# A change to a kernel

A Trainium2 kernel in raw Bass. Each change is traced through the code before it is run; then its result is given, and at the end why.

## The inputs

From the reference program:

~~~python
D_MODEL = 1024
BATCH = 1
SEQ = 512
DEPTH = 1
GRID_W = 64
CTX_LEN = 256
EPS = 1e-6
MLA_HEADS = 8
MLA_NOPE = 64
MLA_ROPE = 32
MLA_V_HEAD = 64
MLA_Q_LORA = 384
MLA_KV_LORA = 256
MLA_WIDTH = MLA_HEADS * MLA_V_HEAD
MLA_SCALE = (MLA_NOPE + MLA_ROPE) ** -0.5
ROPE_AXIS_DIM = MLA_ROPE // 2
ROPE_THETA = 10000.0
Q_BLOCK = 128
GLA_HEADS = 4
GLA_HEAD_K = 128
GLA_HEAD_V = 128
GLA_KEY = GLA_HEADS * GLA_HEAD_K
GLA_VALUE = GLA_HEADS * GLA_HEAD_V
GLA_QSCALE = GLA_HEAD_K ** -0.5
GATE_RANK = 16
GATE_NORM = 16.0
GLA_CHUNK = 64
D_FF = 2816
CONV_W = 3
IN_SPLITS = (MLA_Q_LORA, MLA_KV_LORA, MLA_ROPE, GLA_KEY, GLA_KEY, GLA_VALUE, GLA_VALUE, 2 * GATE_RANK, 2 * D_MODEL)
IN_COLS = sum(IN_SPLITS)
DEPTH_2 = 4
N_MIXERS = 3
N_A = (DEPTH_2 + 2) // 3
N_B = (DEPTH_2 + 1) // 3
N_C = DEPTH_2 // 3
D_RNN = 1280
A_HEADS = 16
A_HEAD_DIM = D_RNN // A_HEADS
A_CONV = 4
LRU_C = 8.0
D_SGU = D_MODEL
SGU_CHUNK = 128
SGU_GROUPS = 8
SGU_GROUP_DIM = D_SGU // SGU_GROUPS
C_CONV = 3
def setup_inputs(seed=0):
    out = dict(first_inputs(seed))
    for name, value in second_inputs(seed + 1).items():
        if name != "x":
            out[name + "_2"] = value
    return out
def setup_inputs(seed=0):
    import zlib
    import numpy as np
    out = dict(_drawn_inputs(seed))
    spreads = {}
    factors = {'b_ada': 2.752,
     'norm1_g': 3.047,
     'q_norm_g': 8.0,
     'kv_norm_g': 7.597,
     'gla_b_decay': 6.361,
     'gla_norm_g': 6.332,
     'conv_b': 39.556,
     'a_gate_a_b_2': 3.757,
     'norm2_g': 7.045}
    for name, (base, spread) in spreads.items():
        noise = np.random.default_rng([zlib.crc32(name.encode()), seed]).standard_normal(out[name].shape)
        drawn = base * np.exp(spread * noise) if base else spread * noise
        out[name] = jnp.asarray(drawn.astype(out[name].dtype))
    for name, factor in factors.items():
        out[name] = (out[name] * factor).astype(out[name].dtype)
    return out
~~~

## The kernel

This version passes the check below. Parts that the changes do not touch are left out, as marked.

~~~python
from contextlib import ExitStack
import numpy as np
import concourse.bass as bass
from concourse import mybir
F32 = mybir.dt.float32
F32R = mybir.dt.float32r
ALU = mybir.AluOpType
ACT = mybir.ActivationFunctionType
AX = mybir.AxisListType
P = 128
D = 1024
KT = D // P
# ... lines 13 to 18 left out
SLOTS = 4
BANKS = 4
TP = 8
LAYERS = 4
RT = 1280 // P
HALF = RT // 2
FF2 = 4 * D // P
UG = FF2 // 8
# ... lines 27 to 38 stand in the diff
    if group + 3 < SG:
        SPATIAL_ORDER.append(("u", group + 3))
QL, KVL = 384 // P, 256 // P
HEADS, NOPE, ROPE = 8, 64, 32
QK = NOPE + ROPE
MLA_SCALE = float(QK) ** -0.5
# ... lines 45 to 47 left out
CHUNK = 64
# ... lines 49 to 68 left out
    at, n = {part: OUT_AHEAD + i for i, part in enumerate(AHEAD)}, OUT_KVNORM + 2
    for name, i, count in gla_order():
        at[name, i] = n
# ... lines 72 to 123 left out
def build(nc, io, names, upto=None, start_x=False):
    n_panels = io["weights"].shape[0]
    with ExitStack() as whole:
        def sem(name):
            return whole.enter_context(nc.semaphore(name))
        def sb(name, shape, dt=F32):
            return whole.enter_context(nc.sbuf_tensor(name, shape, dt))
# ... lines 131 to 134 left out
        w_hi = sb("w_hi", [P, SLOTS, TP * P], F32R)
        w_lo = sb("w_lo", [P, SLOTS, TP * P], F32R)
# ... lines 137 to 141 left out
        square_sum, root, rstd = (norms[:, 2 + i, :] for i in range(3))
# ... lines 143 to 145 left out
        def col(name, i=0):
            return table[:, names[name] + i:names[name] + i + 1]
# ... lines 148 to 152 left out
        overlay("rec", rec_x=([P, RT, T], F32), rec_hi=([P, RT, T], F32R), rec_lo=([P, RT, T], F32R),
                rec_a=([P, RT, T], F32), rec_u=([P, HALF, T], F32), rec_sq=([P, T], F32))
# ... lines 155 to 162 left out
        M = memory
        acc = whole.enter_context(nc.psum_tensor("acc", [P, BANKS, T], F32))
        stat = whole.enter_context(nc.psum_tensor("stat", [P, T], F32))
        side = whole.enter_context(nc.psum_tensor("side", [P, 3, T], F32))
# ... lines 167 to 170 left out
        out_made = sem("out_made")
        out_taken = [sem(f"out_taken{b}") for b in range(BANKS)]
# ... lines 173 to 179 left out
        root_made = sem("root_made")
        rstd_made = sem("rstd_made")
        hid_hi_made = sem("hid_hi_made")
        hid_lo_made = sem("hid_lo_made")
        rec_cl_exp = sem("rec_cl_exp")
        rec_cl_ln = sem("rec_cl_ln")
# ... lines 186 to 191 stand in the diff
        rec_tanh = sem("rec_tanh")
        rec_decay = sem("rec_decay")
        rec_ratio = sem("rec_ratio")
        rec_sqrt = sem("rec_sqrt")
        rec_b = sem("rec_b")
        rec_scan = sem("rec_scan")
# ... lines 198 to 210 left out
        sgu_hi_made = sem("sgu_hi_made")
        sgu_lo_made = sem("sgu_lo_made")
        cnv_zeroed = sem("cnv_zeroed")
        cnv_step = sem("cnv_step")
        cnv_y = sem("cnv_y")
        cnv_hi_made = sem("cnv_hi_made")
# ... lines 217 to 223 stand in the diff
        first_out = {}
        n = 0
        if not start_x:
            n = FIRST_OUTS
        for layer in range(LAYERS):
            first_out["mix", layer] = n
            n += (A_OUTS, B_OUTS, C_OUTS)[layer % 3]
            first_out["mlp", layer] = n
            n += M_OUTS
        last_norm = n
        CONSTS = 48
        NORM0 = 0 if start_x else FIRST_NORMS
        PE_NORMS = 0 if start_x else 2
        H_SKIP = 0
# ... lines 238 to 244 stand in the diff
            eng.wait_ge(out_made, turn.value(o + 1) if turn else o + 1)
        def wait_taken(eng, o, turn=None):
            v = o // BANKS + 1
            eng.wait_ge(out_taken[o % BANKS], turn.value(v, turn.rate // BANKS) if turn else v)
        def mix_down(layer):
            return first_out["mlp", layer] - KT
# ... lines 251 to 259 stand in the diff
            mod = fb("mod", [P, 6 * KT, 2])
            gain1 = fb("gain1", [P, 2, KT])
            gain2 = fb("gain2", [P, 2 * KT])
            products = fb("products", [P, 6 * KT, 2])
            identity = fb("identity", [P, P])
            rope = fb("rope", [P, T])
# ... lines 266 to 274 left out
            with ExitStack() as part:
                def fa(name, shape, dt=F32):
                    return part.enter_context(nc.sbuf_tensor(name, shape, dt))
                with ExitStack() as norm_part:
# ... lines 279 to 281 left out
                    norm_part.enter_context(nc.sbuf_tensor("ada_n_room", [P, 2, D], F32))
                    cvec = norm_part.enter_context(nc.sbuf_tensor("cvec", [P, D], F32))
                    norm_part.enter_context(nc.sbuf_tensor("mod_room", [P, D], F32))
# ... lines 285 to 305 left out
                with nc.sbuf_tensor("rope_q", [P, 2, T], F32) as rope_q:
# ... lines 307 to 312 left out
            with ExitStack() as part:
                om_hi = fa("om_hi", [P, 4, T], F32R)
                om_lo = fa("om_lo", [P, 4, T], F32R)
                with ExitStack() as att:
                    def ft(name, shape, dt=F32):
                        return att.enter_context(nc.sbuf_tensor(name, shape, dt))
# ... lines 319 to 461 left out
        def first_block_pe(pe, turn, next_tile, mm, begin_out, project, tile, norm_sum, skip_to_panel):
            def both(parts_a, parts_b, wa, wb, ready=None):
                a, b = begin_out(), begin_out()
                n = len(parts_a)
                for k in range(n):
# ... lines 467 to 475 left out
                    if k == n - 1:
                        ia.then_inc(out_made, 1)
                    ib = mm(b[:, 0:wb], w_lo[:, slot, cols], bh, False, k == n - 1)
                ib.then_inc(out_made, 1)
            h_parts = [(h_hi[:, k, :], h_lo[:, k, :]) for k in range(KT)]
# ... lines 481 to 489 left out
            def first_two():
                a, b = begin_out(), begin_out()
                pe.wait_ge(panel_made, 1)
                for k in range(KT + SECOND_LAG):
                    if k < KT:
# ... lines 495 to 499 left out
                        if k == KT - 1:
                            ins.then_inc(out_made, 1)
# ... lines 502 to 511 left out
                ins.then_inc(out_made, 1)
                tile[0] += 2 * TP
            pe.wait_ge(silu_made, 1)
            for j in range(KT):
                ada_block(j)
                if j == 1:
                    pe.wait_ge(summed, KT)
                    pe.matmul(stat[:, :], ones[:, :], square_sum[:, :], start=True, stop=True).then_inc(first_stat, 1)
# ... lines 520 to 526 left out
            for k in range(KT):
                pe.wait_ge(squared, KT + k + 1)
                pe.matmul(stat[:, 0:C], ones[:, :], ctx_squares[:, k, :], start=(k == 0), stop=(k == KT - 1)).then_inc(summed, 1)
# ... lines 530 to 535 left out
            outs = [begin_out() for _ in range(4)] + [side[:, 1, :], side[:, 2, :]]
            for k in range(KT):
# ... lines 538 to 541 left out
                for tb in range(KB):
                    hi, lo = (h_hi, h_lo) if tb < 4 else (hc_hi, hc_lo)
# ... lines 544 to 547 left out
                    if k == KT - 1 and tb < 4:
                        ins.then_inc(out_made, 1)
# ... lines 550 to 552 left out
            def token_sums(tiles, n, at):
# ... lines 554 to 558 left out
                ins.then_inc(out_made, 1)
# ... lines 560 to 562 left out
            def gla_part(name, i):
# ... lines 564 to 568 left out
                if name == "gate":
# ... lines 570 to 574 left out
                    for c0, c1 in ((0, T), (T, TC)):
                        out = begin_out()
                        pe.matmul(out[:, 0:c1 - c0], decay_w[rows, P * h:P * h + P], glow[rows, c0:c1], start=True,
                                  stop=True).then_inc(out_made, 1)
                if name == "turned":
# ... lines 580 to 582 left out
                    for b0, b1 in ((0, 4), (4, KB)):
# ... lines 584 to 586 left out
                        ins.then_inc(out_made, 1)
                if name == "intra":
# ... lines 589 to 593 left out
                    ins.then_inc(out_made, 1)
                if name == "added":
# ... lines 596 to 605 left out
                    ins.then_inc(out_made, 1)
# ... lines 607 to 611 left out
                if name == "sum":
# ... lines 613 to 616 left out
                    ins.then_inc(out_made, 1)
                if name == "spread":
                    pe.wait_ge(head_diag, i + 1)
                    out = begin_out()
                    pe.matmul(out[:, :], ones[:, :], square[:, i % 2, :], start=True, stop=True).then_inc(out_made, 1)
                if name == "keys":
                    pe.wait_ge(key_diag, 1)
                    for c0, c1 in ((0, T), (T, TC)):
                        out = begin_out()
                        pe.matmul(out[:, 0:c1 - c0], ones[:, :], key_spread[:, c0:c1], start=True, stop=True)\
                          .then_inc(out_made, 1)
# ... lines 628 to 663 left out
            for tb in range(KB):
# ... lines 665 to 671 left out
                ins.then_inc(out_made, 1)
            def scores(u):
                assert turn.out == out_scores(u)
                h, qb = unit_of(u)
                for c0, c1 in ((0, T), (T, TC)):
                    out = begin_out()
                    pe.matmul(out[:, 0:c1 - c0], q_t[0:QK, h, P * qb:P * qb + P], k_t[0:QK, h, c0:c1],
                              start=True, stop=True).then_inc(out_made, 1)
# ... lines 680 to 687 left out
            def values(group, blocks):
                pair, half = group // 2, group % 2
# ... lines 690 to 749 left out
        def first_block_act(act, feed):
# ... lines 751 to 864 left out
            def sum_decays(u):
                last = slice(CHUNK - 1, T, CHUNK) if u % 2 == 0 else slice(0, T, CHUNK)
# ... lines 867 to 955 left out
            def exps(u):
# ... lines 957 to 960 left out
                for i, (c0, c1) in enumerate(((0, T), (T, TC))):
                    act.activation(prob[:, u % 2, c0:c1], bank(o + i)[:, 0:c1 - c0], ACT.Exp, scale=score_scale[:, 0, qb:qb + 1],
                                   bias=att_stat[:, u % 2, 1:2], accum_out=att_stat[:, u % 2, 2 + i:3 + i])\
# ... lines 964 to 1001 left out
            def high(group, i):
# ... lines 1003 to 1027 left out
        def first_block_dve(dve, feed, feed_low):
# ... lines 1029 to 1036 left out
            def own(ins, s, count):
# ... lines 1038 to 1118 left out
            dve.tensor_copy(v_tok[:, 4, :], side[:, 1, :]).then_inc(side_taken, 1)
            dve.tensor_copy(v_tok[:, 5, :], side[:, 2, :]).then_inc(side_taken, 1)
# ... lines 1121 to 1166 left out
            def head_inverses(h):
                wait_taken(dve, OUT_GLA["sum", h])
# ... lines 1169 to 1314 left out
            for k in range(KT + 1):
# ... lines 1316 to 1320 left out
                if k:
                    dve.wait_ge(h_hi_made, 2 * KT + k)
                    dve.scalar_tensor_tensor(out=h_lo[:, k - 1, :], in0=spare_bank[(k - 1) % 2], scalar=mod[:, 3 * KT + k - 1, 0:1],
                                             in1=h_hi[:, k - 1, :].bitcast(F32), op0=ALU.add, op1=ALU.subtract).then_inc(h_lo_made, 1)
            def grid(ap):
                return ap.rearrange("p (r c) -> p r c", r=GRID_H)
            def convolved(o, j):
                src, conv = grid(bank(o)), grid(ff_conv[:, j % 2, :])
                wait_made(dve, o)
                link(dve.tensor_scalar(conv, src, col("conv_w", FF1 * 4 + j), col("conv_b", j), ALU.mult, ALU.add))
                around = [tap for tap in range(9) if tap != 4]
                for tap in around:
                    r, c = tap // 3 - 1, tap % 3 - 1
                    r0, r1, c0, c1 = max(0, -r), GRID_H - max(0, r), max(0, -c), GRID_W - max(0, c)
                    out = conv[:, r0:r1, c0:c1]
                    ins = dve.scalar_tensor_tensor(out=out, in0=src[:, r0 + r:r1 + r, c0 + c:c1 + c],
                                                   scalar=col("conv_w", FF1 * tap + j), in1=out, op0=ALU.mult, op1=ALU.add)
                    if tap != around[-1]:
                        link(ins)
                take(ins, o)
# ... lines 1341 to 1349 left out
            def up(group):
                first, n = out_ff_up(group), len(FF1_GROUPS[group])
# ... lines 1352 to 1360 left out
            def both_sums(k):
# ... lines 1362 to 1376 left out
                dve.scalar_tensor_tensor(out=h_lo[:, k, :], in0=x[:, k, :], scalar=gain2[:, KT + k:KT + k + 1],
                                         in1=h_hi[:, k, :].bitcast(F32), op0=ALU.mult, op1=ALU.subtract).then_inc(h_lo_made, 1)
# ... lines 1379 to 1390 left out
        def load_panel(eng, slot, panel):
            eng.dma_start(w_raw[:, slot, :], io["weights"][panel].rearrange("p t c -> p (t c)")).then_inc(raw_in[slot], 16)
# ... lines 1393 to 1420 left out
        def _(pool):
            half = TP * P // 2
            def high(slot):
                pool.tensor_scalar(w_hi[:, slot, 0:half], w_raw[:, slot, 0:half], 1.0, 1.0, ALU.mult, ALU.mult)
                pool.tensor_scalar(w_hi[:, slot, half:], w_raw[:, slot, half:], 1.0, 1.0, ALU.mult, ALU.mult).then_inc(hi_made, 1)
            def low_then_high(slot, made, landed, used):
# ... lines 1427 to 1433 left out
                pool.tensor_tensor(w_lo[:, slot, half:], w_raw[:, slot, half:], w_hi[:, slot, half:].bitcast(F32),
                                   ALU.subtract).then_inc(panel_made, 1)
# ... lines 1436 to 1441 left out
            first = SLOTS - 1
# ... lines 1443 to 1446 left out
            for n in range(first + SLOTS * turns, n_panels):
                last = n == n_panels - 1
                low_then_high(n % SLOTS, n + 1, None if last else 16 * ((n + 1) // SLOTS + 1), None if last else n + 2 - SLOTS)
        @block.tensor
        def _(pe):
# ... lines 1452 to 1455 left out
            def next_tile():
                t = tile[0]
                tile[0] += 1
                slot = t // TP % SLOTS
                if t % TP == 0:
                    pe.wait_ge(panel_made, turn.value(t // TP + 1))
                    pending[0] = t >= TP
                return slot, slice(P * (t % TP), P * (t % TP) + P)
            def mm(out, lhs, rhs, start, stop, group=False):
                ins = pe.matmul(out, lhs, rhs, start=start, stop=stop, skip_group_check=group)
                if pending[0]:
                    ins.then_inc(panel_used, 1)
                    pending[0] = False
                return ins
# ... lines 1470 to 1472 left out
            def begin_out():
                o = turn.out
                turn.out += 1
                if o >= BANKS:
                    v = o // BANKS
                    pe.wait_ge(out_taken[o % BANKS], turn.value(v, turn.rate // BANKS))
                return bank(o)
            def project(parts, ready=None):
                out = begin_out()
                for k, (hi, lo) in enumerate(parts):
                    slot, cols = next_tile()
                    if ready:
                        ready(k)
                    last = k == len(parts) - 1
                    mm(out, w_hi[:, slot, cols], hi, k == 0, False)
                    mm(out, w_hi[:, slot, cols], lo, False, False)
                    ins = mm(out, w_lo[:, slot, cols], hi, False, last)
                ins.then_inc(out_made, 1)
            h_parts = [(h_hi[:, k, :], h_lo[:, k, :]) for k in range(KT)]
            def down_in_two(parts, ready):
                outs = []
                for ks in (range(0, HALF), range(HALF, len(parts))):
                    for i in range(BANKS):
                        if ks[0] == 0:
                            outs.append(begin_out())
                        out = outs[i]
                        for k in ks:
                            slot, cols = next_tile()
                            if i == 0:
                                ready(k)
                            hi, lo = parts[k]
                            last = k == len(parts) - 1
                            mm(out, w_hi[:, slot, cols], hi, k == 0, False)
                            mm(out, w_hi[:, slot, cols], lo, False, False)
                            ins = mm(out, w_lo[:, slot, cols], hi, False, last)
                        if last:
                            ins.then_inc(out_made, 1)
                for _ in range(BANKS, KT):
                    project(parts)
            def norm_sum(norm):
                pe.wait_ge(summed, KT * (norm + 1))
                if norm:
                    pe.wait_ge(root_made, norm)
                pe.matmul(stat[:, :], ones[:, :], square_sum[:, :], start=True, stop=True).then_inc(stat_made, 1)
# ... lines 1517 to 1534 stand in the diff
                down_in_two([(M["rec_hi"][:, k, :], M["rec_lo"][:, k, :]) for k in range(RT)],
                            lambda k: wait_taken(pe, rec_y_out(inst, k)))
            def spatial(norm):
                for half in range(2):
                    outs = []
                    for k in range(KT):
                        if k % 2 == 0:
                            slot, _ = next_tile()
                            tile[0] += TP - 1
                        if half == 0 and k == KT - 1:
                            pe.wait_ge(rstd_made, norm + 1)
                            for tb in range(4):
                                ins = pe.matmul(side[:, 0, tb:tb + 1], rstd[0:1, P * tb:P * tb + P], ones[0:1, 0:1],
                                                start=True, stop=True)
                            ins.then_inc(sgu_col, 1)
                        if half == 0:
                            pe.wait_ge(h_lo_made, KT * norm + k + 1 - H_SKIP)
                        if half == 0 and k == KT // 2:
                            norm_sum(norm)
                        cols = slice(512 * (k % 2), 512 * (k % 2) + 512)
                        for tb in range(4):
# ... lines 1556 to 1561 left out
                            if k == KT - 1:
                                ins.then_inc(out_made, 1)
                pe.wait_ge(sgu_masked, 1)
                for kind, g in SPATIAL_ORDER:
# ... lines 1566 to 1574 left out
                    ins.then_inc(out_made, 1)
# ... lines 1576 to 1595 left out
            def mlp(layer, norm):
# ... lines 1597 to 1600 left out
                for group in range(1, UG + 1):
# ... lines 1602 to 1604 left out
                    half = (group - 1) % 2
# ... lines 1606 to 1618 left out
        def _(act):
            def feed(k, norm, gain, x_ready, h_free):
# ... lines 1621 to 1624 left out
                if gain is not None:
                    if k == 0 and h_free:
                        wait_made(act, h_free - 1)
                    act.activation(h_hi[:, k, :], x[:, k, :], ACT.Copy, scale=col(*gain_at(gain, k))).then_inc(h_hi_made, 1)
            def norm_root(norm):
                act.wait_ge(stat_made, norm + 1 - PE_NORMS)
                if norm:
                    act.wait_ge(rstd_made, norm)
                act.activation(root[:, :], stat[:, :], ACT.Sqrt, bias=col("eps_eps" if norm == NORM0 else "eps"), scale=1.0 / D)\
                   .then_inc(root_made, 1)
            def recurrent(inst, layer, norm):
# ... lines 1636 to 1657 stand in the diff
                            act.activation(M["rec_u"][:, i, :], a, ACT.Tanh, scale=rec_cl[:, 2, m:m + 1]).then_inc(rec_tanh, 1)
                            act.activation(decay_square()[i], a, ACT.Exp, scale=rec_cl[:, 0, m:m + 1]).then_inc(rec_tanh, 1)
                        if i:
                            a = M["rec_a"][:, done - RT * inst + i - 1, :]
                            m = cl + done - RT * inst + i - 1
                            act.wait_ge(rec_tanh, 2 * (done + i))
                            act.activation(a, a, ACT.Exp, scale=rec_cl[:, 3, m:m + 1]).then_inc(rec_decay, 1)
                def roots(done, part):
                    for i in part:
                        act.wait_ge(rec_ratio, done + i + 1)
                        act.activation(s_at[i], M["rec_u"][:, i, :], ACT.Sqrt).then_inc(rec_sqrt, 1)
                def gelu(o, m):
                    act.wait_ge(rec_gated, RT * inst + m + 1)
                    act.activation(bank(o), bank(o), ACT.Gelu_apprx_tanh).then_inc(rec_gelu, 1)
                def y_high(o, m):
                    act.wait_ge(rec_y, RT * inst + m + 1)
                    act.activation(M["rec_hi"][:, m, :], bank(o), ACT.Copy).then_inc(rec_hi_made, 1)
                norm_root(norm)
                if inst == 0:
                    act.wait_ge(own_stat, 1)
                    act.activation(square[:, 1, :], side[:, 0, :], ACT.Sqrt, bias=col("eps"), scale=1.0 / D).then_inc(own_root, 1)
# ... lines 1679 to 1700 stand in the diff
                gelu(o + 1, 1)
                y_high(o, 0)
                y_high(o + 1, 1)
                roots(first + HALF, range(HALF))
                gelu(o + 2, 2)
                for m in range(3, RT + 1):
                    if m < RT:
                        gelu(o + m, m)
                    y_high(o + m - 1, m - 1)
            def spatial(layer, norm):
                o = first_out["mix", layer]
# ... lines 1712 to 1715 left out
                for half in range(2):
                    for tb in range(4):
                        wait_made(act, o)
                        act.activation(M["sgu_v"][:, tb, 512 * half:512 * half + 512], bank(o), ACT.Gelu_apprx_tanh,
                                       scale=M["sgu_stat"][:, 0, tb:tb + 1]).then_inc(out_taken[o % BANKS], 1)
# ... lines 1721 to 1730 left out
                for i, (kind, m) in enumerate(SPATIAL_ORDER):
# ... lines 1732 to 1736 left out
                    act.activation(M["sgu_hi"][:, m, :], M["sgu_y"][:, m % 2, :], ACT.Copy).then_inc(sgu_hi_made, 1)
            def short_conv(layer, norm):
                norm_root(norm)
                for m in range(KT):
                    act.wait_ge(cnv_y, m + 1)
                    act.activation(M["cnv_hi"][:, m, :], M["cnv_c"][:, m % 2, :], ACT.Copy).then_inc(cnv_hi_made, 1)
# ... lines 1743 to 1773 left out
            for layer in range(LAYERS)[:upto]:
# ... lines 1775 to 1781 left out
                last = layer == len(range(LAYERS)[:upto]) - 1
                for k in range(KT):
                    feed(k, norm, None if last else ("norm_mix", layer + 1), lambda k: wait_taken(act, o + k), o)
            norm_root(norm)
        @block.vector
        def _(dve):
# ... lines 1788 to 1797 left out
            def feed_low(k, norm, gain):
                name, layer = gain
                dve.wait_ge(h_hi_made, KT * norm + k + 1 - H_SKIP)
                dve.scalar_tensor_tensor(out=h_lo[:, k, :], in0=x[:, k, :], scalar=col(name, KT * layer + k),
                                         in1=h_hi[:, k, :].bitcast(F32), op0=ALU.mult, op1=ALU.subtract).then_inc(h_lo_made, 1)
            def norm_rstd(norm):
                dve.wait_ge(root_made, norm + 1)
                dve.reciprocal(rstd[:, :], root[:, :]).then_inc(rstd_made, 1)
                dve.wait_ge(rstd_made, norm + 1)
            def add_to_x(o, k, turn=None):
                wait_made(dve, o, turn)
                tile = x[:, k, :] if turn is None else x[:, bass.ds(turn.it * SLOTS + k, 1), :].rearrange("p a t -> p (a t)")
                dve.tensor_tensor(tile, bank(o), tile, ALU.add).then_inc(out_taken[o % BANKS], 1)
            def taken(o, turn=None):
                wait_taken(dve, o, turn)
            def split_low(lo, whole_, hi, made_sem):
                dve.tensor_tensor(lo, whole_, hi.bitcast(F32), ALU.subtract).then_inc(made_sem, 1)
            def recurrent(inst, layer, norm):
                o = first_out["mix", layer]
                norm_rstd(norm)
                first = RT * inst
                s_at = scan_input()
# ... lines 1820 to 1830 stand in the diff
                        if back == 0:
                            dve.tensor_scalar(acc_, xr, tap, col("a_conv_b", first + m), ALU.mult, ALU.add).then_inc(rec_tap, 1)
                        else:
# ... lines 1834 to 1845 stand in the diff
                       .then_inc(out_taken[o % BANKS], 1)
                def ratio(done, i):
                    dve.wait_ge(rec_tanh, 2 * (done + i + 1))
                    dve.scalar_tensor_tensor(out=M["rec_u"][:, i, :], in0=decay_square()[i], scalar=1.0,
                                             in1=M["rec_u"][:, i, :], op0=ALU.add, op1=ALU.mult).then_inc(rec_ratio, 1)
# ... lines 1851 to 1857 stand in the diff
                    dve.tensor_tensor_scan(M["rec_x"][:, m, :], M["rec_a"][:, m, :], s_at[i], 0.0, ALU.mult, ALU.add)\
                       .then_inc(rec_scan, 1)
                def gated(o, m):
                    dve.wait_ge(rec_gelu, first + m + 1)
                    dve.wait_ge(rec_scan, first + m + 1)
                    dve.tensor_tensor(bank(o), bank(o), M["rec_x"][:, m, :], ALU.mult).then_inc(rec_y, 1)
                def first_norm(i):
                    if i == 0:
                        dve.wait_ge(own_root, 1)
                        dve.reciprocal(square[:, 1, :], square[:, 1, :]).then_inc(own_rstd, 1)
                        dve.wait_ge(own_rstd, 1)
                    for k in range(2 * i - 2, 2 * i):
                        if 0 <= k < KT:
# ... lines 1871 to 1908 stand in the diff
                scaled_bank(o, rec_gated)
                ratio(first + HALF, 2)
                ratio(first + HALF, 3)
                scaled_bank(o + 1, rec_gated)
                ratio(first + HALF, 4)
                for m in range(2):
# ... lines 1915 to 1917 left out
                scaled_bank(o + 2, rec_gated)
                scanned(first + HALF, 0, gates[1])
                scanned(first + HALF, 1, gates[1])
                scaled_bank(o + 3, rec_gated)
                scanned(first + HALF, 2, gates[1])
                gated(o + 2, 2)
                scanned(first + HALF, 3, gates[1])
                y_low(o + 2, 2)
                scaled_bank(o + 4, rec_gated)
# ... lines 1927 to 1939 left out
            def spatial(layer, norm):
# ... lines 1941 to 1947 left out
                dve.tensor_copy(M["sgu_stat"][:, 0, :], side[:, 0, 0:4]).then_inc(sgu_col_taken, 1)
# ... lines 1949 to 1955 left out
                for kind, g in SPATIAL_ORDER:
                    if kind == "u":
                        wait_made(dve, o)
                        dve.tensor_tensor(M["sgu_u"][:, g, :], bank(o), rstd[:, :], ALU.mult).then_inc(out_taken[o % BANKS], 1)
# ... lines 1960 to 1969 left out
                    ins.then_inc(out_taken[o % BANKS], 1)
# ... lines 1971 to 1978 left out
            def short_conv(layer, norm):
# ... lines 1980 to 1983 left out
                for m in range(KT):
# ... lines 1985 to 1989 left out
                    dve.tensor_tensor(g, bank(o), rstd[:, :], ALU.mult).then_inc(out_taken[o % BANKS], 1)
                    taken(o)
                    wait_made(dve, o + 1)
                    dve.tensor_tensor(xv, bank(o + 1), rstd[:, :], ALU.mult).then_inc(out_taken[(o + 1) % BANKS], 1)
# ... lines 1994 to 2004 left out
                    dve.tensor_tensor(b, bank(o + 2), rstd[:, :], ALU.mult).then_inc(out_taken[(o + 2) % BANKS], 1)
# ... lines 2006 to 2013 left out
            def hidden(o, j, half, made, turn=None):
# ... lines 2015 to 2017 left out
                dve.scalar_tensor_tensor(out=M["relu"][:, o % 4, :], in0=bank(o), scalar=0.0, in1=rstd[:, :],
                                         op0=ALU.max, op1=ALU.mult).then_inc(out_taken[o % BANKS], 1)
                dve.wait_ge(hid_hi_made, turn.value(made + 1) if turn else made + 1)
                if turn is None:
                    hi, lo = M["hid_hi"][:, half, j, :], M["hid_lo"][:, half, j, :]
                else:
                    hi, lo = (M[n][:, half, bass.ds(turn.it * SLOTS + j, 1), :].rearrange("p a t -> p (a t)")
# ... lines 2025 to 2065 left out
            for layer in range(LAYERS)[:upto]:
# ... lines 2067 to 2072 left out
                last = layer == len(range(LAYERS)[:upto]) - 1
                add_and_feed(o, norm, None if last else ("norm_mix", layer + 1))
            norm_rstd(norm)
            for k in range(KT):
                dve.scalar_tensor_tensor(out=x[:, k, :], in0=x[:, k, :], scalar=col("last_g", k), in1=rstd[:, :],
# ... lines 2078 to 2080 left out
def packed(tiles):
    n = len(tiles)
    pad = -n % TP
    if pad:
        tiles = np.concatenate([tiles, np.zeros((pad, P, P), tiles.dtype)])
    return tiles.reshape(-1, TP, P, P).transpose(0, 2, 1, 3)
# ... lines 2087 to 2093 stand in the diff
        c0, c1 = max(80 * h, P * m), min(80 * h + 80, P * m + P)
# ... lines 2095 to 2100 stand in the diff
    return np.concatenate([panels_by_column(w, *part) for part in order])
def second_block_panels(g):
    out = []
    for layer in range(LAYERS):
        kind, j = layer % 3, layer // 3
# ... lines 2106 to 2116 stand in the diff
        elif kind == 1:
            w_in, w_out = g["b_w_in_2"][j], g["b_w_out_2"][j]
            for half in range(2):
                for k in range(0, KT, 2):
                    out.append(packed(moving(w_in, k, 2, D + 512 * half, 512)))
            for m in range(KT):
                out.append(packed(panels_by_column(w_in, 0, KT, m)))
            out.append(packed(down_tiles(w_out, KT)))
        else:
            w_in, w_out = g["c_w_in_2"][j], g["c_w_out_2"][j]
            for m in range(KT):
                for part in (1, 2, 0):
                    out.append(packed(panels_by_column(w_in, 0, KT, KT * part + m)))
            for m in range(KT):
                out.append(packed(panels_by_column(w_out, 0, KT, m)))
        w1, w2 = g["mlp_w1_2"][layer], g["mlp_w2_2"][layer]
        up = [packed(panels_by_column(w1, 0, KT, m)) for m in range(FF2)]
# ... lines 2134 to 2150 left out
def second_constants(g):
    w_s, bias = g["b_w_s_2"][0], g["b_s_bias_2"][0]
# ... lines 2153 to 2160 left out
    out, at = {}, 0
# ... lines 2162 to 2179 left out
    out.append(packed(np.concatenate([panels_by_column(uq, 0, QL, m) for m in range(HEADS)])))
    ukv = g["w_ukv"][0].reshape(KVL * P, HEADS, 2, 64)
    uk, uv = (ukv[:, :, i].reshape(KVL * P, HEADS * 64) for i in range(2))
    out.append(packed(np.concatenate([panels_by_column(uk, 0, KVL, m) for m in range(HEADS // 2)])))
# ... lines 2184 to 2186 left out
        out.append(packed(np.concatenate([panels_by_column(g[n][0], 0, 4, m) for n in ("w_br_mla", "w_br_gla")])))
# ... lines 2188 to 2207 left out
def first_constants(g):
# ... lines 2209 to 2217 left out
    same = s // CHUNK == c // CHUNK
# ... lines 2219 to 2222 left out
    tiles = lambda a: np.asarray(a).T.reshape(KT, P, -1).transpose(1, 0, 2)
    return {
        "x": tiles(g["x"][0]), "ctx": tiles(g["ctx"][0]),
        "identity": np.eye(P, dtype=np.float32), "rope": rope,
        "rope_q": np.stack([np.tile(rope[r:r + ROPE], (4, 1)) for r in (64, 96)], 1), "decay_w": decay_w,
# ... lines 2228 to 2237 left out
    columns = first_table(g) | second_table(g)
# ... lines 2239 to 2254 left out
~~~

## The check

Each version is built for the chip and then run in the instruction-level simulator with its race detector on. The run must end, and the outputs must be finite and agree with the reference within bounds. A version can fail by a data race, a semaphore race, a deadlock, NaN or inf, wrong values, a read of memory that it has not written, or a refusal by the build. The simulator fills memory that was never written with NaN and refuses most reads of bytes that still belong to an earlier tile.

## Change 1, to the kernel above

~~~diff
--- before.py
+++ after.py
@@ -27,12 +27,11 @@
 A_TAPS = 4
 C_TAPS = 3
 SG = 8
-def block_diagonal_inputs(m):
-    first = (P * m // 80) * 80
-    last = ((P * m + P - 1) // 80 + 1) * 80 - 1
-    return list(range(first // P, last // P + 1))
-BD = [block_diagonal_inputs(m) for m in range(RT)]
-BD_HALF_PANELS = -(-2 * sum(len(BD[m]) for m in range(HALF)) // TP)
+GATE_PART = P // 2
+GATE_BEGUN = [("a", m) for m in range(HALF)] + [("x", m) for m in range(HALF)]
+GATE_STEPS = [("a", 0, "own"), ("a", 1, "own"), ("a", 0, "shared"), ("a", 2, "own"), ("a", 1, "shared"), ("a", 3, "own"),
+              ("a", 2, "shared"), ("x", 0, "own"), ("a", 4, "own"), ("a", 3, "shared"), ("x", 1, "own"), ("x", 0, "shared"),
+              ("x", 2, "own"), ("x", 1, "shared"), ("x", 3, "own"), ("x", 2, "shared"), ("x", 4, "own"), ("x", 3, "shared")]
 SPATIAL_ORDER = [("u", m) for m in range(3)]
 for group in range(SG):
     SPATIAL_ORDER.append(("mixed", group))
@@ -186,6 +185,8 @@
         rec_cl_made = sem("rec_cl_made")
         rec_tap = sem("rec_tap")
         rec_conv = sem("rec_conv")
+        rec_last_made = sem("rec_last_made")
+        rec_last_taken = sem("rec_last_taken")
         rec_hi_made = sem("rec_hi_made")
         rec_ig = sem("rec_ig")
         rec_xi_made = sem("rec_xi_made")
@@ -217,7 +218,7 @@
         cnv_lo_made = sem("cnv_lo_made")
         scaled = sem("scaled")
         result_out = sem("result_out")
-        A_OUTS = 2 * (HALF + 2 * HALF + HALF) + KT
+        A_OUTS = 2 * (HALF - 1 + 2 * HALF) + RT + KT
         B_OUTS = 8 + KT + KT + KT
         C_OUTS = 3 * KT + KT
         M_OUTS = FF2 + UG * KT
@@ -238,7 +239,7 @@
         def bank(o):
             return acc[:, o % BANKS, :]
         def scan_input():
-            return [side[:, 0, :], side[:, 1, :], side[:, 2, :], stat[:, :], M["rec_u"][:, 4, :]]
+            return [side[:, 2, :], side[:, 1, :], side[:, 0, :], stat[:, :], M["rec_u"][:, 4, :]]
         def decay_square():
             return scan_input()[0:4] + [M["rec_sq"][:, :]]
         def wait_made(eng, o, turn=None):
@@ -251,9 +252,16 @@
         def mlp_down(layer):
             return first_out["mlp", layer] + M_OUTS - KT
         def rec_x_out(inst, m):
-            return first_out["mix", 3 * inst] + m + 2 * HALF * (m // HALF)
+            return first_out["mix", 3 * inst] + m + (2 * HALF - 1) * (m // HALF)
+        def conv_bank(inst, m):
+            return side[:, 2, :] if m % HALF == HALF - 1 else bank(rec_x_out(inst, m))
+        def wait_conv_taken(eng, inst, m):
+            if m % HALF == HALF - 1:
+                eng.wait_ge(rec_last_taken, 2 * inst + m // HALF + 1)
+            else:
+                wait_taken(eng, rec_x_out(inst, m))
         def rec_y_out(inst, m):
-            return first_out["mix", 3 * inst] + 6 * HALF + m
+            return first_out["mix", 3 * inst] + 2 * (3 * HALF - 1) + m
         with ExitStack() as first:
             def fb(name, shape, dt=F32):
                 return first.enter_context(nc.sbuf_tensor(name, shape, dt))
@@ -1517,18 +1525,57 @@
             def ready_h(norm):
                 return lambda k: pe.wait_ge(h_lo_made, KT * norm + k + 1 - H_SKIP)
             def recurrent(inst, norm):
+                rec = [(M["rec_hi"][:, k, :], M["rec_lo"][:, k, :]) for k in range(RT)]
+                def last_conv(half):
+                    if half:
+                        pe.wait_ge(rec_scan, RT * inst + 1)
+                    out = side[:, 2, :]
+                    for k, (hi, lo) in enumerate(h_parts):
+                        slot, cols = next_tile()
+                        mm(out, w_hi[:, slot, cols], hi, k == 0, False)
+                        mm(out, w_hi[:, slot, cols], lo, False, False)
+                        ins = mm(out, w_lo[:, slot, cols], hi, False, k == KT - 1)
+                    ins.then_inc(rec_last_made, 1)
+                def gate_products(half):
+                    outs = {}
+                    begun = iter(GATE_BEGUN)
+                    for gate, i, kind in GATE_STEPS:
+                        slot, cols = next_tile()
+                        m = HALF * half + i
+                        if kind == "own":
+                            while (gate, i) not in outs:
+                                outs[next(begun)] = begin_out()
+                            wait_conv_taken(pe, inst, m)
+                            hi, lo = rec[m]
+                            mm(outs[gate, i], w_hi[:, slot, cols], hi, True, False)
+                            mm(outs[gate, i], w_hi[:, slot, cols], lo, False, False)
+                            mm(outs[gate, i], w_lo[:, slot, cols], hi, False, False)
+                            continue
+                        ends = i + 1 == HALF - 1
+                        wait_conv_taken(pe, inst, m + 1)
+                        low, high = slice(0, GATE_PART), slice(GATE_PART, P)
+                        here, there = outs[gate, i], outs[gate, i + 1]
+                        (up_hi, up_lo), (own_hi, own_lo) = rec[m + 1], rec[m]
+                        mm(here, w_hi[low, slot, cols], up_hi[low, :], False, False)
+                        mm(there, w_hi[high, slot, cols], own_hi[high, :], False, False)
+                        mm(here, w_hi[low, slot, cols], up_lo[low, :], False, False)
+                        mm(there, w_hi[high, slot, cols], own_lo[high, :], False, False)
+                        mm(here, w_lo[low, slot, cols], up_hi[low, :], False, True).then_inc(out_made, 1)
+                        ins = mm(there, w_lo[high, slot, cols], own_hi[high, :], False, ends)
+                        if ends:
+                            ins.then_inc(out_made, 1)
                 for half in range(2):
                     for m in range(HALF):
+                        if m == HALF - 1:
+                            last_conv(half)
+                            continue
                         project(h_parts, ready_h(norm) if half == 0 and m == 0 else None)
                         if half == 0 and m == 0:
                             norm_sum(norm)
                             if inst == 0:
                                 pe.wait_ge(own_summed, KT)
                                 pe.matmul(side[:, 0, :], ones[:, :], square[:, 0, :], start=True, stop=True).then_inc(own_stat, 1)
-                    for m in range(HALF * half, HALF * half + HALF):
-                        for gate in range(2):
-                            project([(M["rec_hi"][:, k, :], M["rec_lo"][:, k, :]) for k in BD[m]],
-                                    lambda i, m=m: wait_taken(pe, rec_x_out(inst, BD[m][i])))
+                    gate_products(half)
                     skip_to_panel()
                 for m in range(RT):
                     project(h_parts)
@@ -1636,22 +1683,26 @@
                 o = first_out["mix", layer]
                 cl = RT * inst
                 s_at = scan_input()
-                def conv_high(o, m):
+                def conv_high(m):
                     act.wait_ge(rec_conv, RT * inst + m + 1)
-                    act.activation(bank(o), M["rec_x"][:, m, :], ACT.Copy)
+                    act.activation(conv_bank(inst, m), M["rec_x"][:, m, :], ACT.Copy)
                     act.activation(M["rec_hi"][:, m, :], M["rec_x"][:, m, :], ACT.Copy).then_inc(rec_hi_made, 1)
-                def gates(o, m):
-                    wait_made(act, o)
-                    act.activation(M["rec_a"][:, m, :], bank(o), ACT.Sigmoid,
-                                   bias=col("a_gate_a_b", RT * inst + m)).then_inc(out_taken[o % BANKS], 1)
-                    wait_made(act, o + 1)
-                    act.activation(bank(o + 1), bank(o + 1), ACT.Sigmoid,
-                                   bias=col("a_gate_x_b", RT * inst + m)).then_inc(rec_ig, 1)
+                def gates(o, half):
+                    for i in range(HALF):
+                        m = HALF * half + i
+                        wait_made(act, o + i)
+                        act.activation(M["rec_a"][:, m, :], bank(o + i), ACT.Sigmoid,
+                                       bias=col("a_gate_a_b", RT * inst + m)).then_inc(out_taken[(o + i) % BANKS], 1)
+                    for i in range(HALF):
+                        m, x_o = HALF * half + i, o + HALF + i
+                        wait_made(act, x_o)
+                        act.activation(bank(x_o), bank(x_o), ACT.Sigmoid,
+                                       bias=col("a_gate_x_b", RT * inst + m)).then_inc(rec_ig, 1)
                 def decays(done, gate_o):
                     for i in range(HALF + 1):
                         if i < HALF:
                             a = M["rec_a"][:, done - RT * inst + i, :]
-                            wait_taken(act, gate_o + 2 * i)
+                            wait_taken(act, gate_o + i)
                             if i == 0 and done:
                                 act.wait_ge(rec_scan, done)
                             m = cl + done - RT * inst + i
@@ -1679,22 +1730,20 @@
                     act.wait_ge(own_root, 1)
                 first = RT * inst
                 for m in range(HALF):
-                    conv_high(o + m, m)
-                o += HALF
+                    conv_high(m)
+                o += HALF - 1
                 act.wait_ge(rec_cl_made, 3)
-                for i in range(HALF):
-                    gates(o + 2 * i, i)
+                gates(o, 0)
                 decays(first, o)
                 o += 2 * HALF
-                conv_high(o, HALF)
+                conv_high(HALF)
                 roots(first, range(0, 3))
-                conv_high(o + 1, HALF + 1)
+                conv_high(HALF + 1)
                 roots(first, range(3, HALF))
                 for i in range(2, HALF):
-                    conv_high(o + i, HALF + i)
-                o += HALF
-                for i in range(HALF):
-                    gates(o + 2 * i, HALF + i)
+                    conv_high(HALF + i)
+                o += HALF - 1
+                gates(o, 1)
                 decays(first + HALF, o)
                 o += 2 * HALF
                 gelu(o, 0)
@@ -1820,11 +1869,15 @@
                 def scaled_bank(o, made_sem):
                     wait_made(dve, o)
                     dve.tensor_tensor(bank(o), bank(o), rstd[:, :], ALU.mult).then_inc(made_sem, 1)
-                def convolved(o, m):
-                    xr, acc_ = bank(o), M["rec_x"][:, m, :]
+                def convolved(m):
+                    xr, acc_ = conv_bank(inst, m), M["rec_x"][:, m, :]
                     w = [col("a_conv_w", (A_TAPS * inst + j) * RT + m) for j in range(A_TAPS)]
                     n0 = A_TAPS * (first + m)
-                    scaled_bank(o, rec_tap)
+                    if m % HALF == HALF - 1:
+                        dve.wait_ge(rec_last_made, 2 * inst + m // HALF + 1)
+                    else:
+                        wait_made(dve, rec_x_out(inst, m))
+                    dve.tensor_tensor(xr, xr, rstd[:, :], ALU.mult).then_inc(rec_tap, 1)
                     for back in range(A_TAPS):
                         tap = w[A_TAPS - 1 - back]
                         dve.wait_ge(rec_tap, n0 + back + 1)
@@ -1834,12 +1887,13 @@
                             dve.scalar_tensor_tensor(out=acc_[:, back:], in0=xr[:, 0:T - back], scalar=tap, in1=acc_[:, back:],
                                                      op0=ALU.mult, op1=ALU.add)\
                                .then_inc(rec_conv if back == A_TAPS - 1 else rec_tap, 1)
-                def low(o, m, hi_count):
-                    dve.wait_ge(rec_hi_made, hi_count)
-                    dve.tensor_tensor(M["rec_lo"][:, m, :], bank(o), M["rec_hi"][:, m, :].bitcast(F32), ALU.subtract)\
-                       .then_inc(out_taken[o % BANKS], 1)
-                def conv_low(o, m):
-                    low(o, m, 2 * first + m + 1)
+                def conv_low(m):
+                    dve.wait_ge(rec_hi_made, 2 * first + m + 1)
+                    ins = dve.tensor_tensor(M["rec_lo"][:, m, :], conv_bank(inst, m), M["rec_hi"][:, m, :].bitcast(F32), ALU.subtract)
+                    if m % HALF == HALF - 1:
+                        ins.then_inc(rec_last_taken, 1)
+                    else:
+                        ins.then_inc(out_taken[rec_x_out(inst, m) % BANKS], 1)
                 def inner(o, m):
                     dve.wait_ge(rec_ig, first + m + 1)
                     dve.tensor_tensor(M["rec_x"][:, m, :], bank(o), M["rec_x"][:, m, :], ALU.mult)\
@@ -1851,7 +1905,7 @@
                 def scanned(done, i, gate_o):
                     m = done - first + i
                     dve.wait_ge(rec_sqrt, done + i + 1)
-                    taken(gate_o + 2 * i + 1)
+                    taken(gate_o + HALF + i)
                     dve.tensor_tensor(s_at[i], s_at[i], M["rec_x"][:, m, :], ALU.mult).then_inc(rec_b, 1)
                     dve.wait_ge(rec_b, done + i + 1)
                     dve.wait_ge(rec_decay, done + i + 1)
@@ -1871,38 +1925,41 @@
                             dve.scalar_tensor_tensor(out=x[:, k, :], in0=x[:, k, :], scalar=col("final1", k), in1=square[:, 1, :],
                                                      op0=ALU.mult, op1=ALU.mult).then_inc(x_normed, 1)
                 def y_low(o, m):
-                    low(o, m, 2 * first + RT + m + 1)
+                    dve.wait_ge(rec_hi_made, 2 * first + RT + m + 1)
+                    dve.tensor_tensor(M["rec_lo"][:, m, :], bank(o), M["rec_hi"][:, m, :].bitcast(F32), ALU.subtract)\
+                       .then_inc(out_taken[o % BANKS], 1)
                 for m in range(HALF):
                     if m == HALF - 1:
-                        conv_low(o + m - 1, m - 1)
-                    convolved(o + m, m)
+                        conv_low(m - 1)
+                    convolved(m)
                     if 0 < m < HALF - 1:
-                        conv_low(o + m - 1, m - 1)
-                conv_low(o + HALF - 1, HALF - 1)
-                o += HALF
-                gates = [o, o + 3 * HALF]
+                        conv_low(m - 1)
+                conv_low(HALF - 1)
+                o += HALF - 1
+                gates = [o, o + 3 * HALF - 1]
                 for i in range(HALF):
-                    inner(o + 2 * i + 1, i)
+                    inner(o + HALF + i, i)
                 o += 2 * HALF
-                convolved(o, HALF)
+                convolved(HALF)
                 for i in range(3):
                     ratio(first, i)
-                conv_low(o, HALF)
-                convolved(o + 1, HALF + 1)
+                conv_low(HALF)
+                convolved(HALF + 1)
                 for i in range(3, HALF):
                     ratio(first, i)
-                conv_low(o + 1, HALF + 1)
-                for i in range(2, HALF):
-                    if i == HALF - 1:
-                        conv_low(o + i - 1, HALF + i - 1)
-                    convolved(o + i, HALF + i)
-                    if 2 < i < HALF - 1:
-                        conv_low(o + i - 1, HALF + i - 1)
-                conv_low(o + HALF - 1, 2 * HALF - 1)
-                o += HALF
+                conv_low(HALF + 1)
+                convolved(HALF + 2)
+                scanned(first, 0, gates[0])
+                conv_low(HALF + 2)
+                convolved(HALF + 3)
+                conv_low(HALF + 3)
+                convolved(HALF + 4)
+                conv_low(HALF + 4)
+                o += HALF - 1
+                for i in range(1, HALF):
+                    scanned(first, i, gates[0])
                 for i in range(HALF):
-                    inner(o + 2 * i + 1, HALF + i)
-                    scanned(first, i, gates[0])
+                    inner(o + HALF + i, HALF + i)
                 o += 2 * HALF
                 ratio(first + HALF, 0)
                 ratio(first + HALF, 1)
@@ -2087,7 +2144,7 @@
 def moving(w, k0, kt, c0, cols):
     part = w[P * k0:P * (k0 + kt), c0:c0 + cols]
     return part.reshape(kt, P, cols // P, P).transpose(0, 2, 1, 3).reshape(-1, P, P)
-def block_diagonal(gate_w, m, k):
+def gate_part(gate_w, m, k):
     tile = np.zeros((P, P), gate_w.dtype)
     for h in range(gate_w.shape[0]):
         r0, r1 = max(80 * h, P * k), min(80 * h + 80, P * k + P)
@@ -2095,6 +2152,11 @@
         if r0 < r1 and c0 < c1:
             tile[r0 - P * k:r1 - P * k, c0 - P * m:c1 - P * m] = gate_w[h, r0 - 80 * h:r1 - 80 * h, c0 - 80 * h:c1 - 80 * h]
     return tile
+def gate_tile(gate_w, m, kind):
+    if kind == "own":
+        return gate_part(gate_w, m, m)
+    below, above = gate_part(gate_w, m, m + 1), gate_part(gate_w, m + 1, m)
+    return np.concatenate([below[:GATE_PART], above[GATE_PART:]])
 def down_tiles(w, kt):
     order = [(k0, k1 - k0, m) for k0, k1 in ((0, HALF), (HALF, kt)) for m in range(BANKS)]
     order += [(0, kt, m) for m in range(BANKS, KT)]
@@ -2106,11 +2168,10 @@
         if kind == 0:
             w_in, w_out = g["a_w_in_2"][j], g["a_w_out_2"][j]
             for half in range(2):
-                ms = range(HALF * half, HALF * half + HALF)
-                for m in ms:
+                for m in range(HALF * half, HALF * half + HALF):
                     out.append(packed(panels_by_column(w_in, 0, KT, RT + m)))
-                tiles = [block_diagonal(g[n][j], m, k) for m in ms for n in ("a_gate_a_w_2", "a_gate_x_w_2") for k in BD[m]]
-                out.append(packed(np.stack(tiles)))
+                out.append(packed(np.stack([gate_tile(g[f"a_gate_{gate}_w_2"][j], HALF * half + i, kind)
+                                            for gate, i, kind in GATE_STEPS])))
             for m in range(RT):
                 out.append(packed(panels_by_column(w_in, 0, KT, m)))
             out.append(packed(down_tiles(w_out, RT)))
~~~

### Trace

1. The hunks in order.
   - Constants: `BD` and `BD_HALF_PANELS` go. `GATE_PART` = 64, `GATE_BEGUN` and 18 `GATE_STEPS` arrive.
   - Semaphores `rec_last_made` and `rec_last_taken` are added, and `A_OUTS` changes.
   - `scan_input` swaps side banks 0 and 2. New index helpers appear, and the y offset changes.
   - PE: `last_conv` into `side[:, 2, :]`, and `gate_products` with 64-row matmuls.
   - ACT: `conv_high(m)`; `gates` takes all a, then all x; `decays` waits on `gate_o + i`.
   - DVE: `convolved`, `conv_low`, `scanned`, `y_low`, and the order of the scans.
   - Host: `gate_tile` and the packing of 18 tiles per half.

2. Is any nonzero gate weight lost by the 64-row cut? Heads are 80 wide. Half 0 covers 640 = 8·80 columns, so no head crosses the halves. At 128, head 80..159 gives above rows 80..127 and below rows 0..31. At 256, head 240..319 gives above rows 112..127 and below rows 0..63. At 384, head 320..399 gives above rows 64..127 and below rows 0..15. At 512, head 480..559 gives above rows 96..127 and below rows 0..47. All "below" rows are under 64 and all "above" rows are at least 64. `gate_part(gate_w, m, m + 1)` has inputs of tile m+1 and outputs of tile m. This matches `mm(here, w_hi[low...], up_hi[low, :])`, and `above` matches `there` with `own_hi[high, :]`. Half 1 repeats this at 640.

3. Do panels and tiles agree? Each half has five groups of 8 tiles, of which `last_conv` takes the fifth, then 18 tiles padded to 24. `skip_to_panel` closes the gap, and the host packs the same order from the same `GATE_STEPS`. The old count was 26 tiles, 4 panels; the new one is 3. The uses of `BD_HALF_PANELS`, if any, would be in lines left out; none is printed.

4. Output numbers, with base b. PE half 0 takes conv b..b+3, a gates b+4..b+8, x gates b+9..b+13. Half 1 takes conv b+14..b+17, a b+18..b+22, x b+23..b+27; y starts at b+28. `rec_x_out(inst, 5)` = b+5+9 = b+14, and `rec_y_out` = b+2·14. ACT's o runs b+4, b+14, b+18, b+28. DVE has `gates = [b+4, b+4+14]`, then the same sums. `A_OUTS` = 2·14+10+8 = 46. The old 48 was a multiple of 4 and 46 is not. Does that break a bank rule? The printed users take `o % BANKS` and `o // BANKS`, and `down_in_two` begins four successive outs, so four distinct banks result at any offset.

5. Gate steps by hand. Steps 1-3: a0 own (start), a1 own (start), then a0 shared closes a0 and adds into a1. Step 4 starts a2, step 5 closes a1, step 6 starts a3, step 7 closes a2. Step 8 (x0 own) begins a4 and x0: a4 (b+8) reuses a0's bank and x0 (b+9) reuses a1's; both were closed at steps 3 and 5, so ACT can take them. Step 9 starts a4, and step 10 closes a3 then a4. x1 (b+10) needs a2, x2 (b+11) needs a3, x3 (b+12) needs a4, and x4 (b+13) at step 17 needs x0, closed at step 12. `out_made` rises in the order a0..a4, x0..x4, as `wait_made` assumes. Every own step precedes the shared step that adds into its bank, so `start=True` never clears a partial sum.

6. Row tiles: two TensorE writes from different row tiles to one bank collide, according to the Trainium skill's PSUM page. Within a shared step, low rows go to bank i and high rows to bank i+1, which differ. The next shared step puts low rows into bank i+1. Can it overlap the earlier high-row write? Between every two shared steps stands at least one own step of 128 rows, using both row groups (steps 4, 6, 8-9, 11, 13, 15, 17). Weight and moving slices share start partitions 0 or 64, so the operands are legal.

7. Side bank 2 in half 0. `last_conv` writes it with no explicit wait. In-place earlier users: before it, PE passed `h_lo_made` for all eight k, which follows the previous block's DVE and ACT work on the feed. `own_stat` writes bank side 0, another bank. The first block's last use of side 2 is in lines left out. DVE waits `rec_last_made` ≥ 2·inst+1, scales, and does the taps; ACT `conv_high(4)` waits `rec_conv`, then writes side 2. `conv_low(4)` waits `rec_hi_made` and raises `rec_last_taken` to 1. ACT then writes side 2 as `decay_square()[0]`. Is the DVE read finished? `gates(o, 0)` waited for x4, whose products come after PE's `wait_conv_taken` on m = 4, so the read is ordered.

8. Side 2 in half 1. PE waits `rec_scan` ≥ 10·inst+1. Scan 0 reads `s_at[0]` = side 2 and is the last user: ratio 0, ACT's root 0 (`rec_sqrt`) and the `rec_b` product all precede it. Does PE's wait close a cycle? DVE order is convolved 5, ratios 0-2, low 5, convolved 6, ratios 3-4, low 6, convolved 7, scan 0, low 7, convolved 8, low 8, convolved 9. Scan 0 needs root 0, done by ACT after `conv_high(5)`, and `taken(b+9)`, done by `inner`. None needs `last_conv(1)`. ACT's roots 3, 4 need ratios 3, 4, which stand before low 6 in DVE; low 6 needs only `conv_high(6)`, issued before those roots. No cycle appears.

9. Remaining scans 1-4 run before half 1's `inner`. They need roots and decays of half 0 only. PE's x4 of half 1 waits for inner 0 of half 1, and ACT's `decays` waits `rec_scan` ≥ first+5; both arrive. `conv_low(9)`'s read of side 2 precedes ACT's Exp there through x4 again. y0 (b+28) reuses the bank of b+24, freed by `inner`.

10. Counts. `rec_tap` gets one from scaling and three from back 0..2, so n0 = 4·(first+m) still holds. `rec_hi_made` rises 20 per inst, which fits `2 * first + RT + m + 1`. `rec_last_taken` for inst 1 is 3 and 4. Each new semaphore is raised by one engine, in order.

11. ACT sigmoid on a gates raises `out_taken` and DVE `inner` raises it for x. Successive users of one bank are ordered by `begin_out`, so counts cannot mix. `wait_taken(act, gate_o + i)` and `taken(gate_o + HALF + i)` follow the new layout.

12. No fault is found. The riskiest access is PE's write of `side[:, 2, :]` in half 1, closed by `pe.wait_ge(rec_scan, RT * inst + 1)`; next is the row-tile interleaving, closed by the own step between shared ones. Residual doubt lies in omitted lines: another use of a removed name or of side bank 2. The forecast is a pass.

Verdict before the run: it passes the check (chance of passing: 82 in 100).

### Result

The version failed with a data race.

~~~text
PsumBankConflict: PSUM bank conflict (core 0): PE WRITE(acc) and the earlier PE WRITE(acc) both use PSUM bank 1, partitions 0-31, and nothing orders them: the earlier instruction is PE instruction #4094 and engine PE is only synchronized with PE instructions through #4058. PSUM collision: two Tensor Engine matmuls from different row tiles (stationary operands at SBUF partitions 64 and 0, tiling mode 64x128) write the same PSUM bank quadrant (partitions 0-127 and 0-127) without ordering. The PE array runs different row tiles of one tiling mode concurrently; on trn2 this is NRT error 1004 (PSUM_COLLISION) at 4 or more fp32 columns per matmul and silently wrong sums at 1-2 columns.
Prior Instruction I-5105 :  PE Matmult out=[dt.float32@acc_set+512:[[2048, 128], [1, 512]]] in=[dt.float32r@rec_rec_hi_set+327680:[[5120, 64], [1, 512]], dt.float32r@w_lo_set+264448:[[4096, 64], [1, 128]]] start_tensor_calc=False stop_tensor_calc=False tile_size=(64, 128) tile_position=(64, 0) 
Current Instruction I-5112 :  PE Matmult wait:S[out_taken2]>=72 out=[dt.float32@acc_set+512:[[2048, 128], [1, 512]]] in=[dt.float32r@rec_rec_hi_set+1024:[[5120, 64], [1, 512]], dt.float32r@w_hi_set+2560:[[4096, 64], [1, 128]]] start_tensor_calc=False stop_tensor_calc=False tile_size=(64, 128) tile_position=(0, 0) 
~~~

## Trying a fix

The message names two PE matmuls into PSUM bank 1. The prior one, tile_position (64, 0), reads `rec_hi` tile 0 and `w_lo`: the last `there` write of step ("a", 0, "shared"). The current one, tile_position (0, 0), reads tile 2: the first `here` write of ("a", 1, "shared"). Both target a1's bank. `gate_products` puts only a 128-row own step between them, and queue order does not order row tiles. The same slip recurs at a2, a3 and x1 to x3, in both halves. PE must wait on a completion at or after the earlier high write. `out_made` serves if the closing low write is issued after the high one. At the last pair both outputs close, so a3 must still close before a4; no later low write follows there.

~~~diff
--- before.py
+++ after.py
@@ -1553,4 +1553,7 @@
                             continue
                         ends = i + 1 == HALF - 1
+                        if i:
+                            gate_o = rec_x_out(inst, HALF * half) + HALF - 1
+                            wait_made(pe, gate_o + GATE_BEGUN.index((gate, i - 1)))
                         wait_conv_taken(pe, inst, m + 1)
                         low, high = slice(0, GATE_PART), slice(GATE_PART, P)
@@ -1561,8 +1564,9 @@
                         mm(here, w_hi[low, slot, cols], up_lo[low, :], False, False)
                         mm(there, w_hi[high, slot, cols], own_lo[high, :], False, False)
+                        if not ends:
+                            mm(there, w_lo[high, slot, cols], own_hi[high, :], False, False)
                         mm(here, w_lo[low, slot, cols], up_hi[low, :], False, True).then_inc(out_made, 1)
-                        ins = mm(there, w_lo[high, slot, cols], own_hi[high, :], False, ends)
                         if ends:
-                            ins.then_inc(out_made, 1)
+                            mm(there, w_lo[high, slot, cols], own_hi[high, :], False, True).then_inc(out_made, 1)
                 for half in range(2):
                     for m in range(HALF):
~~~

Each shared step after the first of a gate waits for the previous output's `out_made`, now raised after its last high-row write. Only already issued PE matmuls raise the awaited count, so no cycle arises, and the increments keep their order. Reused banks are ordered through `out_taken`. The numbers start at b+4 and b+18. The remaining risk is a fault hidden behind this one, most likely around side bank 2; a pass is expected. Chance of passing: 80 in 100.

The patched version passed the check.

The run confirms that the waits and the reordered closing writes satisfy the checker in both halves; the patched version was not run on a chip. The patch cures the fault by waiting for a completion. The increment sits one matmul after the high-row write, in the other row tile, so it rests on in-order completion. No other printed place needs mending. The two hunks were not tested apart.

## Why change 1 failed

The deciding rule stands in the message and on the Trainium skill's PSUM page: matmuls from different row tiles must not write one bank quadrant at the same time, and software must synchronise them.

Before the change, `project` built every gate output from full 128-row matmuls, so no row tiles met in a bank.

Harm on a chip is unclear: row-tile writes that run at the same time collide, but three full-row matmuls intervene here, and whether they keep the two tiles apart was not run.

The trace in hindsight. Step 6 went wrong. It found the right pair and the right rule, then closed with "Between every two shared steps stands at least one own step of 128 rows, using both row groups". That an intervening full-array matmul orders two row tiles was an assumption, and the checker does not accept it. The TensorE page reports that matmuls start and complete in program order, but it also shows different row groups running concurrently, so issue order alone does not close the bank rule. In-order completion helps once PE waits on an increment raised at or after the high-row write, as the patched version does.

The printed code showed the gap. The non-final `ins = mm(there, w_lo[high, slot, cols], own_hi[high, :], False, ends)` raised nothing, and the `out_made` increment stood one matmul before it. The waits up to the next low-row write, those of the own step and `wait_conv_taken(pe, inst, m + 1)`, cover other work. Step 12 repeated the false closure. The bank, step and semaphore numbers recounted in steps 4, 5 and 10 hold.

To carry over. When a change splits a matmul's contraction into row tiles, check for each PSUM bank and 32-partition quadrant that a write from one row tile is followed by a semaphore increment, on that matmul or a later one, and a wait for it before another row tile writes there; an intervening full-row matmul does not count for the checker.
